# A change to a kernel

A Trainium2 kernel in raw Bass. Each change is traced through the code before it is run; then its result is given, and at the end why.

## The inputs

From the reference program:

~~~python
D_MODEL = 1024
BATCH = 1
SEQ = 256
DEPTH = 1
CHUNK = 64
LEFT_CHUNKS = 8
BAND = LEFT_CHUNKS + 1
N_HEADS = 16
HEAD_DIM = 64
D_ATTN = N_HEADS * HEAD_DIM
MAX_REL = 128
D_RNN = D_MODEL
N_RG_BLOCKS = 16
RG_BLOCK = D_RNN // N_RG_BLOCKS
CONV_W = 4
RG_C = 8.0
D_FF = ((8 * D_MODEL // 3 + 255) // 256) * 256
IN_COLS = 3 * D_ATTN + 2 * D_RNN + 2 * D_MODEL
EPS = 1e-6
NEG_INF = -1e30
DEPTH_2 = 2
N_MIXERS = 2
DN_HEADS = 8
DN_HEAD_DIM = 128
DN_DIM = DN_HEADS * DN_HEAD_DIM
DN_CONV = 4
DN_CHUNK = 64
DN_IN = 4 * DN_DIM + 2 * DN_HEADS
MB_HEADS = 8
MB_HEAD_DIM = D_MODEL // MB_HEADS
MB_DIM = MB_HEADS * MB_HEAD_DIM
MB_BLOCK = 256
MB_TOPK = 3
MB_QCHUNK = 16
D_FF_2 = 4 * D_MODEL
RMS_EPS = 1e-6
N_DN_LAYERS = (DEPTH_2 + 1) // 2
N_MB_LAYERS = DEPTH_2 // 2
_drawn_inputs = setup_inputs
def setup_inputs(seed=0):
    out = dict(first_inputs(seed))
    for name, value in second_inputs(seed + 1).items():
        if name != "x":
            out[name + "_2"] = value
    return out
def setup_inputs(seed=0):
    import zlib
    import numpy as np
    out = dict(_drawn_inputs(seed))
    spreads = {}
    factors = {'b_merge': 32.961,
     'conv_b': 2.708,
     'b_rg_r': 59.542,
     'b_rg_i': 39.567,
     'mix_norm_g_2': 2.701,
     'dn_out_norm_g_2': 5.394,
     'final_norm_g_2': 7.711,
     'mlp_norm_g_2': 8.0}
    for name, (base, spread) in spreads.items():
        noise = np.random.default_rng([zlib.crc32(name.encode()), seed]).standard_normal(out[name].shape)
        drawn = base * np.exp(spread * noise) if base else spread * noise
        out[name] = __import__('jax').numpy.asarray(drawn.astype(out[name].dtype))
    for name, factor in factors.items():
        out[name] = (out[name] * factor).astype(out[name].dtype)
    return out
~~~

## The kernel

This version passes the check below. Parts that the changes do not touch are left out, as marked.

~~~python
from contextlib import ExitStack
import concourse.bass as bass
from concourse import mybir
F32 = mybir.dt.float32
F32R = mybir.dt.float32r
ALU = mybir.AluOpType
ACT = mybir.ActivationFunctionType
AX_X = mybir.AxisListType.X
P = 128
D = 1024
TOK = 256
KB = D // P
TT = TOK // P
SLOTS = 3
CW = 2048
NCOL = CW // KB
KROWS = CW // D
FF1 = 2816
FF2 = 4096
# ... lines 20 to 26 stand in the diff
]
TOTAL = sum(n for _, n in SEGMENTS)
VECTORS = [
    ("norm_mix_g", 8), ("b_merge", 16), ("conv_w", 32), ("conv_b", 8), ("b_rg_r", 8),
    ("b_rg_i", 8), ("rg_lambda", 8), ("norm_ffn_g", 8), ("final_norm_g", 8),
# ... lines 32 to 37 left out
        self.name, self.first, self.n = name, first, n
def plan():
    out, at = {}, 0
# ... lines 41 to 44 left out
class Step:
    def __init__(self, seg, j, i):
        self.seg, self.j, self.i = seg, j, i
        self.base = seg.first + j
        self.slot = self.base % SLOTS
    def _plus(self, n, per):
        return n if self.i is None else self.i * per + n
    @property
    def rel(self):
        return self._plus(self.j, SLOTS)
    def rel_at(self, off):
        return self._plus(self.j + off, SLOTS)
    def count(self, off=0):
        return self._plus(self.base + 1 + off, SLOTS)
    def local(self, off=0, per=1):
        return self._plus((self.j + 1) * per + off, SLOTS * per)
    def uses(self, ahead=0, per=1):
        return self._plus(((self.base + ahead) // SLOTS + 1) * per, per)
def steps(eng, seg, body, head=0, tail=0):
    for j in range(head):
        body(Step(seg, j, None))
    turns = (seg.n - head - tail) // SLOTS
    at = head
    if turns >= 2:
        with eng.Fori(0, turns, 1) as i:
            for j in range(SLOTS):
                body(Step(seg, head + j, i))
        at += turns * SLOTS
    for j in range(at, seg.n):
        body(Step(seg, j, None))
class Chain:
    def __init__(self, sem):
        self.sem, self.n = sem, 0
    def __call__(self, ins):
        self.n += 1
        ins.then_inc(self.sem, 1)
        return self.n
    def wait(self, eng, n=None):
        eng.wait_ge(self.sem, self.n if n is None else n)
def build(nc, a):
    seg = plan()
    K1 = 1024
    base = -(-nc.sbuf_base // 64) * 64
    def sb(name, shape, dt, kib):
        return nc.alloc_sbuf_tensor_at(name, shape, dt, offset=base + int(kib * K1) // 32 * 32)
    RC = sb("RC", [P, 4], F32, 111.3)
# ... lines 91 to 93 left out
    Z = 111.75
# ... lines 95 to 97 left out
    H = sb("H", [P, KB, TOK], F32, 72)
    XH = sb("XH", [P, KB, TOK], F32R, 80)
    XL = sb("XL", [P, KB, TOK], F32R, 88)
# ... lines 101 to 107 stand in the diff
    TAP = sb("TAP", [P, 1, TOK], F32, 107)
    RSTD = sb("RSTD", [P, TOK], F32, 108)
    WBA = sb("WBA", [P, KB, 16], F32, 109)
    EPSC = sb("EPSC", [P, 1], F32, 109.5)
    SP8 = sb("SP8", [P, 8], F32, 109.6)
    NSP8 = sb("NSP8", [P, 8], F32, 109.7)
# ... lines 114 to 118 left out
    SMALL = sb("SMALL", [P, 6, 16], F32, 110.3)
# ... lines 120 to 122 left out
    BETA = sb("BETA", [P, 16], F32, 111)
    BEG = sb("BEG", [P, 8], F32, 111.1)
    LAST = sb("LAST", [P, 8], F32, 111.2)
# ... lines 126 to 145 stand in the diff
    HL = sb("HL", [P, 32, TOK], F32R, Z + 32)
    SG = sb("SG", [P, SLOTS, 512], F32, Z + 64)
    HP = sb("HP", [P, SLOTS, 512], F32, Z + 70)
# ... lines 149 to 175 left out
    ext_dram = nc.dram_tensor("bias_rows", [16, 384], F32, kind="Internal").ap()
    vec_at, at = {}, 0
    for name, n in VECTORS:
        vec_at[name] = at
        at += n
    def vec(name, j):
        return VEC[:, bass.ds(j + vec_at[name], 1)]
    with ExitStack() as ctx:
        PS = ctx.enter_context(nc.psum_tensor("PS", [P, 8, 512], F32))
# ... lines 185 to 188 left out
        hi_done = sem("hi_done")
        lo_done = sem("lo_done")
# ... lines 191 to 197 stand in the diff
          dve pool sg_done hp_done hh_done hl_done tap0 tap1 tap2 tap3 tapped silu_done ba_done beta_done
          ey_done g_ready gc_sum gc_done sm_ready l2sq l2sum l2sd rnc unit_rows l2done b_done b_read dt_ready
# ... lines 200 to 203 left out
        s_ = type("Sems", (), s)
        block = ctx.enter_context(nc.Block())
        def cols(w, c0, n=NCOL):
            return w.rearrange("(k p) n -> p k n", p=P)[:, :, bass.ds(c0, n)]
# ... lines 208 to 215 stand in the diff
            if name == "mv":
                return cols(a["mb_w_in"], rel * NCOL + 2048)
            if name == "mq":
                return cols(a["mb_w_in"], (rel % 2) * D + (rel // 2) * NCOL)
            if name in ("u0", "u1"):
                return cols(a["mlp_w_up"][int(name[1])], rel * NCOL)
            if name in ("w0", "w1"):
                return rows(a["mlp_w_down"][int(name[1])], rel * KROWS)
# ... lines 224 to 227 left out
        def fetch(eng, st):
            if st.i is not None or st.base >= SLOTS:
                eng.wait_ge(lo_done, st.count(-SLOTS))
            name = st.seg.name
            k = KROWS if name in ("fo", "w0", "w1") else KB
            dst = RAW[:, st.slot, :].rearrange("p (k n) -> p k n", k=k)
            eng.dma_start(dst, source(name, st.rel)).then_inc(raw_in[st.slot], 16)
# ... lines 235 to 238 left out
        def split_hi(act, st, ahead="next"):
            n = ahead_of(st) if ahead == "next" else ahead
            if n is None:
                return
            k = slot_of(st, n)
            act.wait_ge(raw_in[k], st.uses(n, 16))
            if st.i is not None or st.base + n >= SLOTS:
                act.wait_ge(mm_done, st.count(n - SLOTS))
            act.activation(WH[:, k], RAW[:, k], ACT.Copy).then_inc(hi_done, 1)
        def split_lo(dve, st, ahead="next"):
            n = ahead_of(st) if ahead == "next" else ahead
            if n is None:
                return
            k = slot_of(st, n)
            dve.wait_ge(hi_done, st.count(n))
            dve.tensor_tensor(WL[:, k], RAW[:, k], WH[:, k].bitcast(F32), ALU.subtract).then_inc(lo_done, 1)
# ... lines 255 to 261 left out
        def multiply(pe, st, xh, xl, pieces=None, tokens_out=False, between=None):
            pe.wait_ge(lo_done, st.count())
            bank_free(pe, st)
            h = WH[:, st.slot].rearrange("p (k n) -> p k n", k=KB)
            l = WL[:, st.slot].rearrange("p (k n) -> p k n", k=KB)
            for b in range(2):
                if b and between:
                    between()
                out = PS[:, st.slot, b * TOK:(b + 1) * TOK]
                part = slice(b * P, b * P + P)
                for k in range(KB):
                    if pieces is not None and b == 0 and k % 2 == 0:
                        pe.wait_ge(pieces[0], pieces[1] + k // 2 + 1)
                    if tokens_out:
                        mm = product_t(pe, out, xh[:, k, part], xl[:, k, part], h[:, k], l[:, k], k == 0, k == KB - 1)
                    else:
                        mm = product(pe, out, h[:, k, part], l[:, k, part], xh[:, k], xl[:, k], k == 0, k == KB - 1)
            mm.then_inc(mm_done, 1)
# ... lines 280 to 283 left out
        def multiply_rows(pe, st, ready):
# ... lines 285 to 288 left out
            first = st.i is None and st.j == 0
# ... lines 290 to 308 left out
        FINAL = 6
# ... lines 310 to 331 left out
        def norm_high(act, m, p, squares=squares):
            wait_h(act, m, p)
            if m != FINAL:
                for j in (2 * p, 2 * p + 1):
                    ins = act.activation(XH[:, j], H[:, j], ACT.Copy, scale=weight(m, j))
# ... lines 337 to 339 left out
        def norm_low(dve, m, p):
            dve.wait_ge(s_.xh_ready, 4 * m + p + 1)
            for j in (2 * p, 2 * p + 1):
                ins = dve.scalar_tensor_tensor(out=XL[:, j], in0=H[:, j], scalar=weight(m, j), in1=XH[:, j].bitcast(F32),
# ... lines 344 to 371 left out
        def norm_root(act, m):
            act.wait_ge(s_.sum_done, m + 1)
            if m == 2:
                act.activation(SDC[:, 0:2], PS[:, 4, 0:4].rearrange("p (c x) -> p c x", x=2)[:, :, 0], ACT.Sqrt,
                               bias=EPSC[:], scale=1.0 / D).then_inc(s_.sd_done, 1)
                act.wait_ge(s_.second_in, 1)
                act.activation(SDC[:, 2:4], SDC[:, 2:4], ACT.Sqrt, bias=EPSC[:], scale=1.0 / D).then_inc(s_.sd_done, 1)
            elif m == FINAL:
                act.activation(RH[:], PS[:, 4, 0:TOK], ACT.Sqrt, bias=EPSC[:], scale=1.0 / D).then_inc(s_.sd_done, 1)
            else:
                act.activation(SDC[:, 0:2], PS[:, 4, 0:2], ACT.Sqrt, bias=EPSC[:], scale=1.0 / D).then_inc(s_.sd_done, 1)
# ... lines 383 to 392 left out
        def norm_scale(dve, ch, m):
# ... lines 394 to 407 left out
            else:
                dve.wait_ge(s_.sd_done, m + 1 + (m > 2))
                dve.reciprocal(RC[:, 0:2], SDC[:, 0:2]).then_inc(s_.rc_ready, 1)
                dve.wait_ge(s_.rows_ready, m + 1)
            ch(dve.tensor_copy(RSTD[:], PS[:, 5, 0:TOK]))
            ch.wait(dve)
            if m in (3, 5):
                ch(dve.tensor_tensor(RSTD[:], RSTD[:], RSTD[:], ALU.mult))
                ch.wait(dve)
        def by_rows(n):
            return RSTD[:, None, :].to_broadcast([P, n, TOK])
        def scale_rows(dve, sg, m):
            for b in range(4):
                if b < 3:
                    dve.wait_ge(s_.rows_done, 3 * h4_no[sg.name] - 2 + b)
                else:
                    dve.wait_ge(mm_done, sg.first + sg.n)
# ... lines 425 to 431 left out
        def add_rows(pool, sg):
            for b in range(4):
                pool.wait_ge(s_.rows_scaled, 4 * h4_no[sg.name] - 3 + b)
                hb = H[:, 2 * b:2 * b + 2, :]
                ins = pool.tensor_tensor(hb, hb, XN[:, 2 * b:2 * b + 2, :], ALU.add)
                if b < SLOTS:
                    ins.then_inc(freed[b], sum(1 for c in range(sg.first, sg.first + sg.n) if c % SLOTS == b))
                else:
                    ins.then_inc(s_.h4, 1)
        SCALE = {False: 64.0 ** -0.5, True: 128.0 ** -0.5}
        OUTB = (7, 3, 4, 7)
        def heads(n):
            for e in range(2):
                if n < 8:
                    rows_, j = slice(64 * e, 64 * e + 64), n
                    yield 2 * n + e, QK[rows_, j], QK[rows_, 8 + j], slice((2 * n + e) * 64, (2 * n + e) * 64 + 64), PS[rows_, 7, 0:TOK]
# ... lines 448 to 453 stand in the diff
                mm = pe.matmul(PS[:, 3 + e, P:384], q[:, P:TOK], k[:, 0:TOK], start=True, stop=True)
            mm.then_inc(s_.scored, 1)
        def attn_shift(dve, ch, n):
# ... lines 457 to 468 left out
            for e in range(2):
                for t, w in ((0, P), (1, TOK)):
                    ch.wait(dve, ch.n - 3)
                    ch(dve.tensor_reduce(out=NMX[:, 2 * e + t:2 * e + t + 1], in_=PR[:, e, P * t:P * t + w],
                                         axis=AX_X, op=ALU.max))
            ch.wait(dve)
            dve.tensor_scalar(NMX[:], NMX[:], -SCALE[True] if moba else -1.0, None, ALU.mult).then_inc(s_.shifted, 1)
        def attn_exp(act, n):
            act.wait_ge(s_.shifted, n + 1)
            for e in range(2):
                for t, w in ((0, P), (1, TOK)):
                    i = 2 * e + t
                    pr = PR[:, e, P * t:P * t + w]
                    act.activation(pr, pr, ACT.Exp, bias=NMX[:, i:i + 1], scale=SCALE[True] if n >= 8 else 1.0,
                                   accum_out=SUM[:, i:i + 1]).then_inc(s_.exped, 1)
        def attn_scale(dve, ch, n):
            dve.wait_ge(s_.exped, 4 * n + 4)
            ch(dve.reciprocal(RSUM[:], SUM[:]))
            ch.wait(dve)
            for e in range(2):
                for t, w in ((0, P), (1, TOK)):
                    pr = PR[:, e, P * t:P * t + w]
                    dve.tensor_scalar(pr, pr, RSUM[:, 2 * e + t:2 * e + t + 1], None, ALU.mult).then_inc(s_.scaled, 1)
        def attn_turn(pe, n):
            pe.wait_ge(s_.scaled, 4 * n + 4)
            if n:
                pe.wait_ge(s_.pt_ready, 2 * n)
            for e in range(2):
                for b in range(3):
                    mm = pe.transpose(PS[:, 5 + e, P * b:P * b + P], PR[:, e, P * b:P * b + P], IDENT[:])
            mm.then_inc(s_.turned, 1)
        def turned_to(n):
            return PT if n < 8 else PTM[:, n - 8]
        def attn_pt(act, n):
            act.wait_ge(s_.turned, n + 1)
            for e in range(2):
                act.activation(turned_to(n)[:, e], PS[:, 5 + e, 0:384], ACT.Copy).then_inc(s_.pt_ready, 1)
        def attn_pv(pe, n):
            pe.wait_ge(s_.pt_ready, 2 * n + 2)
            if n in (9, 10):
                pe.wait_ge(s_.shifted, 12)
            elif n:
# ... lines 511 to 519 stand in the diff
                return slice(n, n + 1), PS[:, 7, 0:TOK].rearrange("p (c t) -> p c t", c=1)
            return slice(2 * (n - 8), 2 * (n - 8) + 2), PS[:, OUTB[n - 8], :].rearrange("p (c t) -> p c t", c=2)
        def attn_oh(act, n):
            act.wait_ge(s_.pv_done, n + 1)
            b, ps = out_blocks(n)
            act.activation(OH[:, b], ps, ACT.Copy).then_inc(s_.oh_done, 1)
        def attn_ol(dve, n):
            dve.wait_ge(s_.oh_done, n + 1)
            b, ps = out_blocks(n)
            dve.tensor_tensor(OL[:, b], ps, OH[:, b].bitcast(F32), ALU.subtract).then_inc(s_.ol_done, 1)
# ... lines 530 to 532 left out
        def moba_step(t):
            return Step(seg["mq"], t, None) if t < 8 else Step(seg["mv"], t - 8, None)
        def two(ap):
            return ap.rearrange("p (c t) -> p c t", c=2)
        def bank(st):
            return two(PS[:, st.slot, :])
        @block.sync
        def _(sp):
# ... lines 541 to 547 stand in the diff
            sp.wait_ge(s_.out_done, 64)
        @block.gpsimd
        def _(pool):
            pc = Chain(s_.pool)
            pc(pool.memset(ONES[:], 1.0))
            pool.memset(EPSC[:], EPS).then_inc(s_.const, 1)
# ... lines 554 to 565 stand in the diff
            pool.wait_ge(s_.row_in, 48)
            fg, g3 = vec_at["final_norm_g"], vec_at["mix_norm_g_2"]
            pc(pool.memset(W2[:, :, 0:1], 1.0))
            pc(pool.tensor_tensor(W2[:, :, 1], VEC[:, fg:fg + KB], VEC[:, fg:fg + KB], ALU.mult))
            pc(pool.tensor_tensor(G23[:], VEC[:, fg:fg + KB], VEC[:, g3:g3 + KB], ALU.mult))
            pc.wait(pool)
            pool.tensor_tensor(WBA[:], WBA[:], G23[:, :, None].to_broadcast([P, KB, 16]), ALU.mult).then_inc(s_.prep, 1)
            norm_add(pool, pc, 0)
            iot = nc.alloc_sbuf_tensor_at("IOT", [P, TOK], mybir.dt.int32, offset=base + int((Z + 89) * K1))
            pc(pool.iota(iot[:], pattern=[[1, TOK]], base=-P, channel_multiplier=-1))
            pc.wait(pool)
            pc(pool.tensor_copy(NALI[:], iot[:]))
# ... lines 578 to 589 stand in the diff
                    pc.wait(pool)
                    pc(pool.tensor_scalar(TAP[:, 0], XR[:, j, t:t + TOK], vec("conv_w", 8 * t + j), 1.0, ALU.mult, ALU.mult))
                    pc.wait(pool)
                    ins = pool.tensor_tensor(XN[:, j], XN[:, j], TAP[:, 0], ALU.add)
                    if t < 3:
                        pc(ins)
# ... lines 596 to 606 stand in the diff
            pool.wait_ge(s_.gl_done, 1)
            for p in range(4):
# ... lines 609 to 614 stand in the diff
            pc(pool.memset(LM[:], 1.0))
            pc.wait(pool)
            pc(pool.affine_select(out=TRI[:], in_=TRI[:], compare_op=ALU.is_ge, fill=0.0, base=0,
                                  pattern=[[1, P]], channel_multiplier=-1))
            pc(pool.affine_select(out=NEGL[:], in_=NEGL[:], compare_op=ALU.is_gt, fill=NEG, base=0,
                                  pattern=[[-1, P]], channel_multiplier=1))
            pc(pool.affine_select(out=NEGU[:], in_=NEGU[:], compare_op=ALU.is_ge, fill=NEG, base=0,
                                  pattern=[[1, P]], channel_multiplier=-1))
            for l in range(7):
# ... lines 624 to 626 left out
                pc.wait(pool)
                pc(pool.affine_select(out=m[:, :, 0, :], in_=m[:, :, 0, :], compare_op=ALU.is_ge, fill=0.0, base=-w,
                                      pattern=[[-2 * w, P // (2 * w)], [0, w]], channel_multiplier=1))
                pc.wait(pool)
                pc(pool.affine_select(out=m[:, :, 0, :], in_=m[:, :, 0, :], compare_op=ALU.is_ge, fill=0.0, base=2 * w - 1,
                                      pattern=[[2 * w, P // (2 * w)], [0, w]], channel_multiplier=-1))
            norm_add(pool, pc, 1)
            add_rows(pool, seg["fo"])
            pool.wait_ge(mm_done, seg["fo"].first + seg["fo"].n)
            pc.wait(pool)
            pool.memset(UQ[:, :, 0:3], 0.0).then_inc(s_.uq_zero, 1)
            def last_tap(st):
                w = VEC[:, bass.ds(st.rel_at(-1) * 2 + vec_at["dn_conv_w_2"] + 72, 2), None].to_broadcast([P, 2, TOK])
                y = QKV[:, bass.ds(st.rel_at(-1) * 2, 2), :]
                pool.wait_ge(freed[slot_of(st, -1)], st.uses(-1))
                if st.i is not None or st.j > 1:
                    pool.wait_ge(s_.tapped, st.local(-2))
                pool.tensor_tensor(TAP2[:], UQ[:, bass.ds(st.rel_at(-1) * 2, 2), 3:TOK + 3], w, ALU.mult).then_inc(s_.tap3, 1)
# ... lines 645 to 649 left out
            for g in range(4):
                am = AM[:, 4 * g:4 * g + 4]
                pool.wait_ge(s_.d_done, 2 * g + 1)
                pool.tensor_tensor(am, am, BETA[:, 4 * g:4 * g + 4, None].to_broadcast([P, 4, P]), ALU.mult).then_inc(s_.ab_done, 1)
# ... lines 654 to 659 left out
            for l in range(7):
                for g in range(4):
# ... lines 662 to 669 left out
                    pool.tensor_tensor(CM[:, 4 * g:4 * g + 4], AM[:, 4 * g:4 * g + 4],
                                       LM[:, l, None, :].to_broadcast([P, 4, P]), ALU.mult).then_inc(s_.c_done, 1)
            pool.wait_ge(s_.zs_done, 4)
            pool.tensor_scalar(ZS[:], ZS[:], vec("dn_out_norm_g_2", 0), 1.0, ALU.mult, ALU.mult).then_inc(s_.zg_done, 1)
# ... lines 674 to 678 left out
        def hidden_hi(act, st, width):
            k = slot_of(st, -1)
            act.activation(hid(HH, st, width), HP[:, k, 0:width * TOK].rearrange("p (c t) -> p c t", c=width),
                           ACT.Copy).then_inc(s_.hh_done, 1)
# ... lines 683 to 690 left out
        def silu_ready(act, st):
            act.wait_ge(freed[slot_of(st, -1)], st.uses(-1))
# ... lines 693 to 697 left out
        def _(act):
            act.dma_start(VEC[:], a["vectors"]).then_inc(s_.vec_in, 16)
            act.dma_start(EXT[:, 127:384], a["rel_reversed"]).then_inc(s_.tab_in, 16)
            act.dma_start(AROW[:], a["dn_a_log"].partition_broadcast(P)).then_inc(s_.row_in, 16)
# ... lines 702 to 708 stand in the diff
            for p in range(4):
                squares(act, 0, p)
            split_hi(act, first, 1)
            act.wait_ge(s_.wri_zero, 1)
# ... lines 713 to 715 left out
                    act.dma_start(WRI[64 * e:64 * e + 64, r, :, 64 * e:64 * e + 64],
                                  a[w].rearrange("(j e) d f -> e d j f", e=2)[e]).then_inc(s_.wri_in, 16)
# ... lines 718 to 743 stand in the diff
                act.wait_ge(s_.gates_done, 2 * j + 1)
                act.activation(RR[:, j], RR[:, j], ACT.Exp, scale=NSP8[:, j:j + 1]).then_inc(s_.ea_done, 1)
# ... lines 746 to 775 stand in the diff
            def mix_high(p):
                act.wait_ge(s_.mix_ready, p + 1)
                act.activation(OH[:, 2 * p:2 * p + 2], MIX[:, 2 * p:2 * p + 2], ACT.Copy).then_inc(s_.mh_done, 1)
            for st in (Step(seg["ro"], j, None) for j in range(4)):
                split_hi(act, st)
# ... lines 781 to 790 left out
            def gate(st):
# ... lines 792 to 799 left out
                act.activation(SG[:, st.slot, 0:TOK], SG[:, st.slot, 0:TOK], ACT.Silu).then_inc(s_.sg_done, 1)
# ... lines 801 to 814 left out
            def tap0(st):
                for b in range(2):
                    blk = st.rel_at(-1) * 2 + b
                    act.activation(QKV[:, bass.ds(blk, 1), :], UQ[:, bass.ds(blk, 1), 0:TOK], ACT.Copy,
                                   scale=vec("dn_conv_w_2", blk)).then_inc(s_.tap0, 1)
# ... lines 820 to 822 left out
            def dq(st):
# ... lines 824 to 830 left out
                if st.i is None and st.j == 1:
                    act.wait_ge(s_.ba_done, 1)
                    for c in range(TT):
                        act.activation(BETA[:, 8 * c:8 * c + 8], PS[:, 3, 256 + 16 * c:264 + 16 * c], ACT.Sigmoid,
                                       scale=RC[:, c:c + 1]).then_inc(s_.beta_done, 1)
# ... lines 836 to 929 left out
        def _(dve):
            ch = Chain(s_.dve)
            def softplus(n, ready):
                v = [SMALL[:, i, 0:n] for i in range(6)]
                ch.wait(dve)
                dve.scalar_tensor_tensor(out=v[1], in0=v[0], scalar=-1.0, in1=v[0], op0=ALU.mult, op1=ALU.max).then_inc(s_.ey_done, 1)
                dve.wait_ge(s_.sm_ready, ready)
                ch(dve.tensor_scalar(v[2], v[1], 2.0, None, ALU.add))
                ch.wait(dve)
                ch(dve.reciprocal(v[2], v[2]))
                ch.wait(dve)
                ch(dve.tensor_tensor(v[2], v[2], v[1], ALU.mult))
                ch.wait(dve)
                ch(dve.tensor_tensor(v[3], v[2], v[2], ALU.mult))
                ch.wait(dve)
                ch(dve.tensor_scalar(v[4], v[3], 1.0 / 17, None, ALU.mult))
                for k in range(7, 0, -1):
                    ch.wait(dve)
                    ch(dve.scalar_tensor_tensor(out=v[4], in0=v[4], scalar=1.0 / (2 * k + 1), in1=v[3], op0=ALU.add, op1=ALU.mult))
                ch.wait(dve)
                ch(dve.scalar_tensor_tensor(out=v[4], in0=v[4], scalar=1.0, in1=v[2], op0=ALU.add, op1=ALU.mult))
                ch(dve.tensor_scalar(v[5], v[0], 0.0, None, ALU.max))
                ch.wait(dve)
                ch(dve.scalar_tensor_tensor(out=v[5], in0=v[4], scalar=2.0, in1=v[5], op0=ALU.mult, op1=ALU.add))
                ch.wait(dve)
                return v[5]
            def read_out(st, out, by=None):
# ... lines 957 to 994 stand in the diff
                dve.wait_ge(s_.th_done, 4 * h + 4)
                ch(dve.tensor_tensor(MU[:, hb], RR[:, hb], RR[:, hb], ALU.mult))
                ch.wait(dve)
                dve.scalar_tensor_tensor(out=MU[:, hb], in0=MU[:, hb], scalar=1.0, in1=TH[:, hb], op0=ALU.add,
                                         op1=ALU.mult).then_inc(s_.mu_ready, 1)
            def scan(h):
# ... lines 1001 to 1025 stand in the diff
                dve.tensor_tensor(XL[:, blk], XN[:, blk], XH[:, blk].bitcast(F32), ALU.subtract).then_inc(s_.y_done, 1)
            def mix_lo(p):
                blk = slice(2 * p, 2 * p + 2)
                dve.wait_ge(s_.mh_done, p + 1)
                dve.tensor_tensor(OL[:, blk], MIX[:, blk], OH[:, blk].bitcast(F32), ALU.subtract).then_inc(s_.ml_done, 1)
            for st in (Step(seg["ro"], j, None) for j in range(4)):
                blk = slice(2 * st.j, 2 * st.j + 2)
                split_lo(dve, st)
                if st.j:
                    mix_lo(st.j - 1)
                dve.wait_ge(mm_done, st.count())
                dve.tensor_tensor(MU[:, blk], bank(st), GAB[:, 8 + 2 * st.j:10 + 2 * st.j], ALU.mult).then_inc(freed[st.slot], 1)
                dve.wait_ge(freed[st.slot], st.base // SLOTS + 1)
                dve.tensor_tensor(MIX[:, blk], MIX[:, blk], MU[:, blk], ALU.add).then_inc(s_.mix_ready, 1)
            mix_lo(3)
            def residual(name, m):
                for st in (Step(seg[name], j, None) for j in range(4)):
# ... lines 1043 to 1046 left out
                    dve.wait_ge(mm_done, st.count())
                    dve.tensor_tensor(hb, hb, bank(st), ALU.add).then_inc(freed[st.slot], 1)
# ... lines 1049 to 1054 left out
            def up(st):
# ... lines 1056 to 1060 left out
                dve.wait_ge(mm_done, st.count())
                dve.tensor_tensor(SG[:, st.slot, 0:TOK], PS[:, st.slot, 0:TOK], RSTD[:], ALU.mult).then_inc(s_.sg_in, 1)
                dve.wait_ge(s_.sg_done, st.local())
                dve.tensor_tensor(HP[:, st.slot, 0:TOK], PS[:, st.slot, TOK:512], SG[:, st.slot, 0:TOK], ALU.mult).then_inc(freed[st.slot], 1)
# ... lines 1065 to 1084 left out
            def dq(st):
# ... lines 1086 to 1088 left out
                if st.i is None and st.j == 1:
# ... lines 1090 to 1093 left out
                    sp = softplus(16, 3)
# ... lines 1095 to 1243 left out
            dve.wait_ge(s_.sd_done, FINAL + 2)
            ch(dve.reciprocal(RSTD[:], RH[:]))
            ch.wait(dve)
            for p in range(4):
                for j in (2 * p, 2 * p + 1):
                    ins = dve.scalar_tensor_tensor(out=XN[:, j], in0=H[:, j], scalar=weight(FINAL, j), in1=RSTD[:],
                                                   op0=ALU.mult, op1=ALU.mult)
                ins.then_inc(s_.xout, 1)
        @block.tensor
        def _(pe):
            def times_x(m, tokens_out=False):
                def body(st):
                    if st.i is not None:
                        return multiply(pe, st, XH, XL, None, tokens_out)
                    multiply(pe, st, XH, XL, None if st.j else (s_.xl_ready, 4 * m), tokens_out,
# ... lines 1259 to 1299 stand in the diff
            steps(pe, seg["wo"], lambda st: multiply(pe, st, OH, OL, (s_.ml_done, 0) if st.j == 0 else None))
            steps(pe, seg["fi"], times_x(1), head=2)
            banks_free(pe, seg["fo"])
            steps(pe, seg["fo"], lambda st: multiply_rows(pe, st, st.local(0, 2)), head=1, tail=1)
            def four(b):
                return PS[:, b, :].rearrange("p (n i) -> p n i", n=4)
            def rows_of(t, first, b):
# ... lines 1307 to 1538 left out
~~~

## The check

Each version is built for the chip and then run in the instruction-level simulator with its race detector on. The run must end, and the outputs must be finite and agree with the reference within bounds. A version can fail by a data race, a semaphore race, a deadlock, NaN or inf, wrong values, a read of memory that it has not written, or a refusal by the build. The simulator fills memory that was never written with NaN and refuses most reads of bytes that still belong to an earlier tile.

## Change 1, to the kernel above

~~~diff
--- before.py
+++ after.py
@@ -20,7 +20,7 @@
 NEG = -1.0e30
 EPS = 1e-6
 SEGMENTS = [
-    ("qk", 8), ("v", 4), ("xg", 8), ("gab", 8), ("ao", 4), ("ro", 4), ("wo", 4),
+    ("xr", 4), ("qk", 8), ("v", 4), ("gr", 4), ("gab", 8), ("ao", 4), ("ro", 4), ("wo", 4),
     ("fi", FF1 // P), ("fo", FF1 // P // KROWS),
     ("dq", 12), ("dz", 4), ("do", 4), ("u0", 16), ("w0", 16),
     ("mq", 8), ("mv", 4), ("mo", 4), ("u1", 16), ("w1", 16),
@@ -101,7 +101,6 @@
     XN = sb("XN", [P, KB, TOK], F32, 96)
     VEC = sb("VEC", [P, NVEC], F32, 104)
     IDENT = sb("IDENT", [P, P], F32, 105)
-    FLIP = sb("FLIP", [P, P], F32, Z + 88.25)
     ONES = sb("ONES", [P, P], F32, 105.5)
     NALI = sb("NALI", [P, TOK], F32, 106)
     RH = sb("RH", [P, TOK], F32, 107)
@@ -126,20 +125,19 @@
     QK = sb("QK", [P, 16, TOK], F32, Z + 0)
     VT = sb("VT", [P, TT, D], F32, Z + 16)
     BIAS = sb("BIAS", [P, 16, TOK], F32, Z + 24)
-    BREV = sb("BREV", [P, 16, TOK], F32, Z + 40)
-    OH = sb("OH", [P, KB, TOK], F32R, Z + 40)
-    OL = sb("OL", [P, KB, TOK], F32R, Z + 48)
+    OH = sb("OH", [P, KB, TOK], F32R, Z + 64.25)
+    OL = sb("OL", [P, KB, TOK], F32R, Z + 72.25)
     XR = sb("XR", [P, KB, TOK + 3], F32, Z + 56)
-    GR = sb("GR", [P, KB, TOK], F32, Z + 64.25)
+    GR = sb("GR", [P, KB, TOK], F32, Z + 56)
     WRI = sb("WRI", [P, 2, KB, P], F32, Z + 72.25)
-    PR = sb("PR", [P, 2, 384], F32, Z + 80.25)
+    PR = sb("PR", [P, 2, 384], F32, Z + 88.25)
     PTM = sb("PTM", [P, 4, 2, 384], F32, Z + 24)
-    PT = sb("PT", [P, 2, 384], F32, Z + 83.25)
-    EXT = sb("EXT", [16, 384], F32, Z + 86.25)
-    GAB = sb("GAB", [P, 16, TOK], F32, Z + 0)
-    RR = sb("RR", [P, KB, TOK], F32, Z + 24)
-    RI = sb("RI", [P, KB, TOK], F32, Z + 32)
-    TH = sb("TH", [P, KB, TOK], F32, Z + 56)
+    PT = sb("PT", [P, 2, 384], F32, Z + 91.25)
+    EXT = sb("EXT", [16, 384], F32, Z + 80.25)
+    GAB = sb("GAB", [P, 16, TOK], F32, Z + 40)
+    RR = sb("RR", [P, KB, TOK], F32, Z + 40)
+    RI = sb("RI", [P, KB, TOK], F32, Z + 48)
+    TH = sb("TH", [P, KB, TOK], F32, Z + 64.25)
     MIX = sb("MIX", [P, KB, TOK], F32, Z + 16)
     MU = sb("MU", [P, KB, TOK], F32, Z + 80.25)
     HH = sb("HH", [P, 32, TOK], F32R, Z + 0)
@@ -191,7 +189,7 @@
         mm_done = sem("mm_done")
         freed = [sem(f"freed{s}") for s in range(SLOTS)]
         names = """rows_scaled vec_in wri_in kq_done tr_done on2 tab_in ext_ready ext_out bias_in row_in out_done const wri_zero
-          flip_ready bias_masked bias_turned bias_ready sq_done sq_added sum_done sd_done second_in rc_ready
+          bias_masked sq_done sq_added sum_done sd_done second_in rc_ready
           rows_ready rh_ready xh_ready xl_ready rows_done h4 h2 prep gab_done sg_in zs_done xout scored
           shifted exped scaled turned pt_ready pv_done oh_done ol_done conv_done rg_done gates_done th_done
           ea_done mu_ready rt_done ri_done scanned gl_done hs_ready yh_done y_done mix_ready mh_done ml_done
@@ -208,8 +206,8 @@
         def rows(w, r0):
             return w.rearrange("(k p) n -> p k n", p=P)[:, bass.ds(r0, KROWS), :]
         def source(name, rel):
-            if name in ("qk", "v", "xg", "gab"):
-                first = {"qk": 0, "v": 2048, "xg": 3072, "gab": 5120}[name]
+            if name in ("xr", "qk", "v", "gr", "gab"):
+                first = {"xr": 3072, "qk": 0, "v": 2048, "gr": 4096, "gab": 5120}[name]
                 return cols(a["w_in"], rel * NCOL + first)
             if name == "dq" or name == "dz":
                 return cols(a["dn_w_in"], rel * NCOL + (3072 if name == "dz" else 0))
@@ -448,6 +446,8 @@
                 else:
                     h = 2 * (n - 8) + e
                     yield h, QK[:, h], QK[:, 8 + h], slice(h * P, h * P + P), PS[:, OUTB[n - 8], e * TOK:(e + 1) * TOK]
+        def queries(ap, n):
+            return ap[:, ::-1] if n < 8 else ap
         def attn_scores(pe, n):
             for e, (_, q, k, _, _) in enumerate(heads(n)):
                 pe.matmul(PS[:, 3 + e, 0:P], q[:, 0:P], k[:, 0:P], start=True, stop=True)
@@ -511,9 +511,10 @@
                 pe.wait_ge(s_.ol_done, 9 if n == 11 else n)
             for e, (_, _, _, vc, out) in enumerate(heads(n)):
                 pt = turned_to(n)
-                pe.matmul(out[:, 0:P], VT[:, 0, vc], pt[:, e, 0:P], start=True, stop=True, skip_group_check=True)
-                pe.matmul(out[:, P:TOK], VT[:, 0, vc], pt[:, e, P:TOK], start=True, stop=False, skip_group_check=True)
-                mm = pe.matmul(out[:, P:TOK], VT[:, 1, vc], pt[:, e, TOK:384], start=False, stop=True, skip_group_check=True)
+                first, past, own = (queries(pt[:, e, P * b:P * b + P], n) for b in range(3))
+                pe.matmul(out[:, 0:P], VT[:, 0, vc], first, start=True, stop=True, skip_group_check=True)
+                pe.matmul(out[:, P:TOK], VT[:, 0, vc], past, start=True, stop=False, skip_group_check=True)
+                mm = pe.matmul(out[:, P:TOK], VT[:, 1, vc], own, start=False, stop=True, skip_group_check=True)
             mm.then_inc(s_.pv_done, 1)
         def out_blocks(n):
             if n < 8:
@@ -541,7 +542,7 @@
             for p in range(4):
                 sp.dma_start(H[:, 2 * p:2 * p + 2], a["x"].rearrange("(j p) t -> p j t", p=P)[:, 2 * p:2 * p + 2]).then_inc(x_in[p], 16)
             for name, n in SEGMENTS:
-                steps(sp, seg[name], lambda st: fetch(sp, st), head=SLOTS if name == "qk" else 0)
+                steps(sp, seg[name], lambda st: fetch(sp, st), head=SLOTS if name == "xr" else 0)
             for p in range(4):
                 sp.wait_ge(s_.xout, p + 1)
                 sp.dma_start(a["out"].rearrange("(j p) t -> p j t", p=P)[:, 2 * p:2 * p + 2], XN[:, 2 * p:2 * p + 2]).then_inc(s_.out_done, 16)
@@ -554,12 +555,9 @@
             pc(pool.memset(WRI[:], 0.0))
             pool.memset(XR[:, :, 0:3], 0.0).then_inc(s_.wri_zero, 1)
             pc(pool.memset(IDENT[:], 0.0))
-            pc(pool.memset(FLIP[:], 0.0))
             pc.wait(pool)
             pool.affine_select(out=IDENT[:], in_=IDENT[:], compare_op=ALU.not_equal, fill=1.0, base=0,
                                pattern=[[-1, P]], channel_multiplier=1).then_inc(s_.const, 1)
-            pool.affine_select(out=FLIP[:], in_=FLIP[:], compare_op=ALU.not_equal, fill=1.0, base=1 - P,
-                               pattern=[[1, P]], channel_multiplier=1).then_inc(s_.flip_ready, 1)
             pool.wait_ge(s_.tab_in, 16)
             pool.tensor_copy(EXT[:, 0:127], EXT[:, 127:128].to_broadcast([16, 127])).then_inc(s_.ext_ready, 1)
             pool.wait_ge(s_.vec_in, 16)
@@ -578,12 +576,9 @@
             pc.wait(pool)
             pool.affine_select(out=NALI[:], in_=NALI[:], compare_op=ALU.is_ge, fill=NEG, base=P,
                                pattern=[[-1, TOK]], channel_multiplier=1).then_inc(s_.const, 1)
-            pool.wait_ge(s_.bias_in, 16)
-            pool.wait_ge(s_.const, 3)
-            pool.memset(BREV[64:P, :, 192:TOK], NEG).then_inc(s_.bias_masked, 1)
             for j in range(KB):
                 if j % 2 == 0:
-                    c = seg["xg"].first + j // 2
+                    c = seg["xr"].first + j // 2
                     pool.wait_ge(freed[c % SLOTS], c // SLOTS + 1)
                 pc(pool.tensor_scalar(XN[:, j], XR[:, j, 0:TOK], vec("conv_w", j), vec("conv_b", j), ALU.mult, ALU.add))
                 for t in range(1, 4):
@@ -596,11 +591,14 @@
                     else:
                         ins.then_inc(s_.conv_done, 1)
                         pool.wait_ge(s_.conv_done, j + 1)
+            pool.wait_ge(s_.bias_in, 16)
+            pool.memset(BIAS[64:P, :, 192:TOK], NEG).then_inc(s_.bias_masked, 1)
+            pool.wait_ge(s_.bias_masked, 1)
+            for j in range(KB):
+                pool.wait_ge(s_.gates_done, 2 * j + 2)
+                pc(pool.tensor_tensor(RI[:, j], RI[:, j], XN[:, j], ALU.mult))
+            pc.wait(pool)
             for h in range(2):
-                for j in range(4 * h, 4 * h + 4):
-                    pool.wait_ge(s_.gates_done, 2 * j + 2)
-                    pc(pool.tensor_tensor(RI[:, j], RI[:, j], XN[:, j], ALU.mult))
-                pc.wait(pool)
                 pool.wait_ge(s_.rt_done, h + 1)
                 hb = slice(4 * h, 4 * h + 4)
                 pool.tensor_tensor(RI[:, hb], RI[:, hb], MU[:, hb], ALU.mult).then_inc(s_.ri_done, 1)
@@ -609,6 +607,7 @@
                 pool.wait_ge(s_.scanned, 2 * p + 2)
                 blk = slice(2 * p, 2 * p + 2)
                 pool.tensor_tensor(XN[:, blk], XN[:, blk], GR[:, blk], ALU.mult).then_inc(s_.hs_ready, 1)
+            pool.wait_ge(s_.pv_done, 8)
             pc(pool.memset(TRI[:], 1.0))
             pc(pool.memset(NEGL[:], 0.0))
             pc(pool.memset(NEGU[:], 0.0))
@@ -702,7 +701,7 @@
             act.dma_start(DTB[:], a["dn_dt_bias"].partition_broadcast(P)).then_inc(s_.row_in, 16)
             act.dma_start(WBA[:], cols(a["dn_w_in"], 4096, 16)).then_inc(s_.row_in, 16)
             act.wait_ge(s_.vec_in, 16)
-            first = Step(seg["qk"], 0, None)
+            first = Step(seg["xr"], 0, None)
             for p in range(4):
                 norm_high(act, 0, p, squares=False)
             split_hi(act, first, 0)
@@ -718,26 +717,7 @@
             act.wait_ge(s_.ext_ready, 1)
             act.dma_start(ext_dram, EXT[:]).then_inc(s_.ext_out, 16)
             act.wait_ge(s_.ext_out, 16)
-            act.dma_start(BREV[:], bass.AP(tensor=ext_dram.tensor, offset=0, ap=[[1, P], [384, 16], [1, TOK]])).then_inc(s_.bias_in, 16)
-            def qk(st):
-                split_hi(act, st)
-                if st.i is None and st.j == 0:
-                    act.wait_ge(s_.const, 1)
-                    norm_root(act, 0)
-                if st.i is None and st.j == 2:
-                    act.wait_ge(s_.ey_done, 1)
-                    act.activation(SMALL[:, 1, 0:8], SMALL[:, 1, 0:8], ACT.Exp, scale=-1.0).then_inc(s_.sm_ready, 1)
-                    for n in range(8):
-                        act.wait_ge(s_.bias_turned, n + 1)
-                        act.activation(BIAS[:, 2 * n:2 * n + 2], two(PS[:, 6 + n % 2, :]), ACT.Copy).then_inc(s_.bias_ready, 1)
-            steps(act, seg["qk"], qk, head=SLOTS)
-            steps(act, seg["v"], lambda st: split_hi(act, st))
-            for st in (Step(seg["xg"], j, None) for j in range(8)):
-                split_hi(act, st)
-                attn_exp(act, st.j)
-                if st.j:
-                    attn_oh(act, st.j - 1)
-                attn_pt(act, st.j)
+            act.dma_start(BIAS[:], bass.AP(tensor=ext_dram.tensor, offset=0, ap=[[1, P], [384, 16], [1, TOK]])).then_inc(s_.bias_in, 16)
             def sigmoid(out, ps, bias):
                 return act.activation(out, ps, ACT.Sigmoid, bias=bias)
             def decay(j):
@@ -746,30 +726,53 @@
             def root(h):
                 act.wait_ge(s_.mu_ready, h + 1)
                 act.activation(MU[:, 4 * h:4 * h + 4], MU[:, 4 * h:4 * h + 4], ACT.Sqrt).then_inc(s_.rt_done, 1)
-            for st in (Step(seg["gab"], j, None) for j in range(8)):
-                j = st.j
-                split_hi(act, st)
-                if j == 0:
-                    attn_oh(act, 7)
-                    act.activation(GR[:], GR[:], ACT.Gelu_apprx_tanh).then_inc(s_.gl_done, 1)
-                if j == 5:
-                    for b in range(4):
-                        decay(b)
+            def gate_pair(j):
                 act.wait_ge(s_.rg_done, j + 1)
                 sigmoid(RR[:, j], PS[:, 3 + j % 2, 0:TOK], vec("b_rg_r", j)).then_inc(s_.gates_done, 1)
                 sigmoid(RI[:, j], PS[:, 3 + j % 2, TOK:512], vec("b_rg_i", j)).then_inc(s_.gates_done, 1)
-                act.wait_ge(freed[st.slot], st.uses())
-                sigmoid(GAB[:, 2 * j], GAB[:, 2 * j], vec("b_merge", 2 * j))
-                sigmoid(GAB[:, 2 * j + 1], GAB[:, 2 * j + 1], vec("b_merge", 2 * j + 1)).then_inc(s_.gab_done, 1)
                 act.wait_ge(s_.gates_done, 2 * j + 1)
                 act.activation(TH[:, j], RR[:, j], ACT.Tanh, scale=SP8[:, j:j + 1]).then_inc(s_.th_done, 1)
+            def merge_gate(c):
+                st = Step(seg["gab"], c, None)
+                act.wait_ge(freed[st.slot], st.uses())
+                for j in (2 * c, 2 * c + 1):
+                    ins = sigmoid(GAB[:, j], GAB[:, j], vec("b_merge", j))
+                ins.then_inc(s_.gab_done, 1)
+            for st in (Step(seg["xr"], j, None) for j in range(4)):
+                split_hi(act, st)
+                if st.j == 0:
+                    act.wait_ge(s_.const, 1)
+                    norm_root(act, 0)
+                if st.j == 2:
+                    act.wait_ge(s_.ey_done, 1)
+                    act.activation(SMALL[:, 1, 0:8], SMALL[:, 1, 0:8], ACT.Exp, scale=-1.0).then_inc(s_.sm_ready, 1)
+            for st in (Step(seg["qk"], j, None) for j in range(8)):
+                split_hi(act, st)
+                gate_pair(st.j)
+            for st in (Step(seg["v"], j, None) for j in range(4)):
+                split_hi(act, st)
+                if st.j == 0:
+                    for b in range(8):
+                        decay(b)
+                if st.j == 1:
+                    root(0)
+                    root(1)
+            for st in (Step(seg["gr"] if j < 4 else seg["gab"], j % 4, None) for j in range(8)):
+                n = st.j if st.seg is seg["gr"] else st.j + 4
+                split_hi(act, st)
+                attn_exp(act, n)
+                if n:
+                    attn_oh(act, n - 1)
+                attn_pt(act, n)
+            for st in (Step(seg["gab"], j, None) for j in range(4, 8)):
+                split_hi(act, st)
+                if st.j == 4:
+                    attn_oh(act, 7)
+                    act.activation(GR[:], GR[:], ACT.Gelu_apprx_tanh).then_inc(s_.gl_done, 1)
+                merge_gate(2 * st.j - 8)
+                merge_gate(2 * st.j - 7)
             for st in (Step(seg["ao"], j, None) for j in range(4)):
                 split_hi(act, st)
-                if st.j == 0:
-                    for b in range(4, 8):
-                        decay(b)
-                    root(0)
-                    root(1)
             for p in range(4):
                 act.wait_ge(s_.hs_ready, p + 1)
                 act.activation(XH[:, 2 * p:2 * p + 2], XN[:, 2 * p:2 * p + 2], ACT.Copy).then_inc(s_.yh_done, 1)
@@ -957,38 +960,11 @@
                 dve.wait_ge(mm_done, st.count())
                 dve.tensor_tensor(out, bank(st), by_rows(2) if by is None else by, ALU.mult).then_inc(freed[st.slot], 1)
             dve.wait_ge(s_.vec_in, 16)
-            first = Step(seg["qk"], 0, None)
+            first = Step(seg["xr"], 0, None)
             for p in range(4):
                 norm_low(dve, 0, p)
             split_lo(dve, first, 0)
             split_lo(dve, first, 1)
-            def qk(st):
-                split_lo(dve, st)
-                if st.i is None and st.j == 0:
-                    norm_scale(dve, ch, 0)
-                read_out(st, QK[:, bass.ds(st.rel * 2, 2), :])
-                if st.i is None and st.j == 1:
-                    lam = vec_at["rg_lambda"]
-                    ch(dve.tensor_scalar(SMALL[:, 0, 0:8], VEC[:, lam:lam + 8], -1.0, None, ALU.mult))
-                    sp = softplus(8, 1)
-                    ch(dve.tensor_scalar(SP8[:], sp, 8.0, None, ALU.mult))
-                    ch(dve.tensor_scalar(NSP8[:], sp, -8.0, None, ALU.mult))
-            steps(dve, seg["qk"], qk, head=SLOTS)
-            def read_v(st):
-                read_out(st, VT[:, :, bass.ds(st.rel * NCOL, NCOL)], RC[:, 0:2, None].to_broadcast([P, TT, NCOL]))
-            def v(st):
-                split_lo(dve, st)
-                read_v(st)
-            steps(dve, seg["v"], v)
-            dve.wait_ge(s_.bias_ready, 8)
-            for st in (Step(seg["xg"], j, None) for j in range(8)):
-                j = st.j
-                attn_shift(dve, ch, j)
-                split_lo(dve, st)
-                attn_scale(dve, ch, j)
-                read_out(st, XR[:, 2 * j:2 * j + 2, 3:TOK + 3] if j < 4 else GR[:, 2 * j - 8:2 * j - 6])
-                if j:
-                    attn_ol(dve, j - 1)
             def one_less_square(h):
                 hb = slice(4 * h, 4 * h + 4)
                 dve.wait_ge(s_.ea_done, 4 * h + 4)
@@ -1001,25 +977,60 @@
                 dve.wait_ge(s_.ri_done, h + 1)
                 for b in range(4 * h, 4 * h + 4):
                     dve.tensor_tensor_scan(XN[:, b], RR[:, b], RI[:, b], 0.0, ALU.mult, ALU.add).then_inc(s_.scanned, 1)
-            for st in (Step(seg["gab"], j, None) for j in range(8)):
+            def tiles(ap):
+                return ap.rearrange("p c (b t) -> p c b t", b=TT)
+            def read_v(st):
+                read_out(st, VT[:, :, bass.ds(st.rel * NCOL, NCOL)], RC[:, 0:2, None].to_broadcast([P, TT, NCOL]))
+            for st in (Step(seg["xr"], j, None) for j in range(4)):
                 split_lo(dve, st)
                 if st.j == 0:
+                    norm_scale(dve, ch, 0)
+                    dve.wait_ge(s_.wri_zero, 1)
+                read_out(st, XR[:, 2 * st.j:2 * st.j + 2, 3:TOK + 3])
+                if st.j == 1:
+                    lam = vec_at["rg_lambda"]
+                    ch(dve.tensor_scalar(SMALL[:, 0, 0:8], VEC[:, lam:lam + 8], -1.0, None, ALU.mult))
+                    sp = softplus(8, 1)
+                    ch(dve.tensor_scalar(SP8[:], sp, 8.0, None, ALU.mult))
+                    ch(dve.tensor_scalar(NSP8[:], sp, -8.0, None, ALU.mult))
+            for st in (Step(seg["qk"], j, None) for j in range(8)):
+                split_lo(dve, st)
+                dve.wait_ge(mm_done, st.count())
+                out = tiles(QK[:, 2 * st.j:2 * st.j + 2])
+                if st.j < 4:
+                    out = out[:, :, :, ::-1]
+                rows_ = tiles(by_rows(2))
+                dve.tensor_tensor(out, tiles(bank(st)), rows_, ALU.mult).then_inc(freed[st.slot], 1)
+            for st in (Step(seg["v"], j, None) for j in range(4)):
+                split_lo(dve, st)
+                if st.j == 1:
+                    one_less_square(0)
+                    one_less_square(1)
+                read_v(st)
+                if st.j == 3:
+                    scan(0)
+            dve.wait_ge(s_.bias_masked, 1)
+            for st in (Step(seg["gr"] if j < 4 else seg["gab"], j % 4, None) for j in range(8)):
+                n = st.j if st.seg is seg["gr"] else st.j + 4
+                attn_shift(dve, ch, n)
+                split_lo(dve, st)
+                attn_scale(dve, ch, n)
+                read_out(st, GR[:, 2 * n:2 * n + 2] if n < 4 else GAB[:, 2 * n - 8:2 * n - 6])
+                if n:
+                    attn_ol(dve, n - 1)
+                if n == 1:
+                    scan(1)
+            for st in (Step(seg["gab"], j, None) for j in range(4, 8)):
+                split_lo(dve, st)
+                if st.j == 4:
                     attn_ol(dve, 7)
-                dve.wait_ge(mm_done, st.count())
-                dve.tensor_tensor(GAB[:, 2 * st.j:2 * st.j + 2], bank(st), by_rows(2), ALU.mult).then_inc(freed[st.slot], 1)
-                if st.j == 5:
-                    one_less_square(0)
+                read_out(st, GAB[:, 2 * st.j:2 * st.j + 2])
             for st in (Step(seg["ao"], j, None) for j in range(4)):
                 j = st.j
                 split_lo(dve, st)
                 dve.wait_ge(mm_done, st.count())
                 dve.wait_ge(s_.gab_done, 8)
                 dve.tensor_tensor(MIX[:, 2 * j:2 * j + 2], bank(st), GAB[:, 2 * j:2 * j + 2], ALU.mult).then_inc(freed[st.slot], 1)
-                if j == 0:
-                    one_less_square(1)
-                if j == 1:
-                    scan(0)
-                    scan(1)
             for p in range(4):
                 blk = slice(2 * p, 2 * p + 2)
                 dve.wait_ge(s_.yh_done, p + 1)
@@ -1259,41 +1270,37 @@
                              between=lambda: norm_point(pe, m, 2 * st.j))
                     norm_point(pe, m, 2 * st.j + 1)
                 return body
-            def qk(st):
-                if st.i is None and st.j == 1:
+            for st in (Step(seg["xr"], j, None) for j in range(4)):
+                if st.j == 1:
                     pe.wait_ge(s_.const, 2)
                 times_x(0)(st)
-                if st.i is None and st.j == 2:
-                    pe.wait_ge(s_.bias_masked, 1)
-                    pe.wait_ge(s_.flip_ready, 1)
-                    for n in range(8):
-                        if n >= 2:
-                            pe.wait_ge(s_.bias_ready, n - 1)
-                        pe.matmul(two(PS[:, 6 + n % 2, :]), FLIP[:], BREV[:, 2 * n:2 * n + 2], start=True, stop=True).then_inc(s_.bias_turned, 1)
-            steps(pe, seg["qk"], qk, head=SLOTS)
-            steps(pe, seg["v"], lambda st: multiply(pe, st, XH, XL, tokens_out=True))
-            c = seg["xg"].first - 1
-            pe.wait_ge(freed[c % SLOTS], c // SLOTS + 1)
-            attn_scores(pe, 0)
-            for st in (Step(seg["xg"], j, None) for j in range(8)):
-                multiply(pe, st, XH, XL)
-                if st.j:
-                    attn_pv(pe, st.j - 1)
-                attn_turn(pe, st.j)
-                if st.j < 7:
-                    attn_scores(pe, st.j + 1)
             pe.wait_ge(s_.wri_in, 64)
-            for st in (Step(seg["gab"], j, None) for j in range(8)):
+            for st in (Step(seg["qk"], j, None) for j in range(8)):
                 j = st.j
                 multiply(pe, st, XH, XL)
-                if j == 0:
-                    attn_pv(pe, 7)
                 pe.wait_ge(s_.conv_done, j + 1)
                 if j >= 2:
                     pe.wait_ge(s_.gates_done, 2 * j - 2)
                 for r in range(2):
                     mm = pe.matmul(PS[:, 3 + j % 2, r * TOK:(r + 1) * TOK], WRI[:, r, j], XN[:, j], start=True, stop=True)
                 mm.then_inc(s_.rg_done, 1)
+            steps(pe, seg["v"], lambda st: multiply(pe, st, XH, XL, tokens_out=True))
+            c = seg["gr"].first - 1
+            pe.wait_ge(freed[c % SLOTS], c // SLOTS + 1)
+            pe.wait_ge(s_.gates_done, 16)
+            attn_scores(pe, 0)
+            for st in (Step(seg["gr"] if j < 4 else seg["gab"], j % 4, None) for j in range(8)):
+                n = st.j if st.seg is seg["gr"] else st.j + 4
+                multiply(pe, st, XH, XL)
+                if n:
+                    attn_pv(pe, n - 1)
+                attn_turn(pe, n)
+                if n < 7:
+                    attn_scores(pe, n + 1)
+            for st in (Step(seg["gab"], j, None) for j in range(4, 8)):
+                multiply(pe, st, XH, XL)
+                if st.j == 4:
+                    attn_pv(pe, 7)
             pe.wait_ge(s_.ol_done, 8)
             steps(pe, seg["ao"], lambda st: multiply(pe, st, OH, OL))
             steps(pe, seg["ro"], lambda st: multiply(pe, st, XH, XL, (s_.y_done, 0) if st.j == 0 else None))
~~~

### Trace

1. Hunks in order.
 - `SEGMENTS`: `xg` 8 is split into `xr` 4 (first) and `gr` 4 (after `v`). The sum up to `gab` stays 4+8+4+4+8 = 28.
 - Layout: `FLIP` and `BREV` go. OH/OL move to Z+64.25/72.25, GR to Z+56 (over XR), PR/PT to Z+88.25/91.25, EXT to Z+80.25, GAB to Z+40 (over RR Z+40 and RI Z+48), TH to Z+64.25.
 - Semaphores `flip_ready`, `bias_turned`, `bias_ready` go.
 - `source`: columns 3072 for `xr`, 4096 for `gr`.
 - `queries`, `attn_pv`: PT is read backwards for n < 8.
 - sync: head only for `xr`.
 - pool: no FLIP; mask on BIAS after the convolution; all eight RI products before the halves; new `pv_done` 8 wait before TRI.
 - act: BIAS loaded directly; gates under `qk`, decay and root under `v`, attention under `gr` and the first half of `gab`, merge gates later.
 - dve and pe: the same regrouping, with Q written reversed.

2. Segment arithmetic. Bases: xr 0, qk 4, v 12, gr 16, gab 20, ao 28. Slots are base % 3. Later segments keep their bases. In sync, `qk` now has head 0 and 8//3 = 2 turns, so it becomes a `Fori`. There `count(-SLOTS)` is i*3 + base + 1 - 3; for i=0, j=0 it is 2, the release of chunk 1, which shares slot 1 with chunk 4. `rel` = i*3+j feeds `rel * NCOL + first`, an expression the old `xg` loop already formed. Trips 6 and 7 are plain Python. Correct.

3. Reversed bias. Old: FLIP made BIAS[i] = BREV[127-i]. New: BIAS[p,h,t] = ext[h, p+t], and score partition p holds query 127-p, because `out = out[:, :, :, ::-1]` reverses each 128-token tile of blocks 0..7 (`st.j < 4`, two blocks each). Query 127-p needs old BIAS[127-p] = BREV[p], which is the new BIAS[p]. The mask on `BIAS[64:P, :, 192:TOK]` is the old BREV mask, so it still hits queries 0..63 against the second chunk. The highest DRAM element read is 127+15*384+255 = 6142, below 6144.

4. Undoing the reversal. The transpose puts score partition p in PT column p. `queries(pt[:, e, P * b:P * b + P], n)` reverses each of the three blocks (q0/k0, q1/k0, q1/k1) separately, so column c is query c again. Keys are not reversed, so VT's partitions match. n >= 8 leaves the AP alone. Is NALI used unflipped for n < 8? The lines of `attn_shift` are left out; NALI's select masks keys later than the query, while the BIAS mask admits later keys inside a chunk, so NALI fits only the other attention.

5. Operand legality. The DVE output has free dims c, b, t = 2, 2, 128 with last step -1: three free dims, which the Trainium skill's page on DVE scalar operands gives as `s3s3d3_tt`'s limit. The input tile views have the same shape. The skill's VectorE page names step ±1 as a packing condition, so a negative step is a legal pattern there. For TensorE's moving operand the skill gives no limit on the sign. This slice is the least supported operand; nothing printed refuses it.

6. Start of `xr`. DVE st 0 does `norm_scale`, then waits `wri_zero`, then writes XR columns 3 onward and increments `freed[0]`. Pool waits `freed[c % SLOTS]` for c = 0,1,2,3 at values 1,1,1,2. Its zeros in columns 0:3 are ordered through DVE's wait. Could conv overwrite XN or TAP/RH while the norm still uses them? Conv starts after `freed`, which follows DVE's wait on `rows_ready`, after PE's sums and broadcast.

7. SP8. `gate_pair(0)` reads SP8 on act; its chain is `rg_done`, `conv_done`, `freed` of chunk 0, and that release precedes SP8. Is it a race? PE's `multiply` of chunk 4 also waits `lo_done` 5. DVE makes that split at xr j=2, after NSP8 at j=1, on a strict FIFO queue. Completion of a later instruction standing for earlier ones is what `norm_low` relies on, with one increment after two writes. Closed by `pe.wait_ge(lo_done, st.count())`.

8. Softplus handshake. DVE at xr j=1 increments `ey_done`, then waits `sm_ready` 1. Act at j=2 first runs `split_hi` for chunk 4, which needs `mm_done` 2 and its raw data, whose fetch needs `lo_done` 2. Both splits were made earlier; no cycle.

9. Gates. PE qk j waits `conv_done` j+1 and, from j=2, `gates_done` 2j-2, i.e. pair j-2 has left bank 3+j%2. Bank 4 held the norm sums, read before DVE's first `freed`. At j=7 the wait is 12. `attn_scores(0)` then waits `gates_done` 16 before reusing banks 3 and 4, and `freed[0]` at 15//3+1 = 6 for chunk 15, so QK and VT are written.

10. Decay, root, scan. Act at v j=0 does eight decays; at j=1 it splits first, then root waits `mu_ready`. DVE at v j=1 splits, waits `ea_done` 4 and 8, `th_done` 4 and 8, and increments `mu_ready`. Pool finishes RI*XN, then answers `rt_done` with `ri_done`. DVE's scan(0) at j=3 and scan(1) at n=1 wait 1 and 2. Nothing here needs a later DVE step.

11. Aliases.
 - GR over XR: first GR write at gr n=0 follows scan(0)'s `ri_done` 1, which follows pool's conv waits.
 - GAB over RR/RI: first write at n=4, after scan(1) at n=1, with DVE's `ch.wait`s on its own later increments in `attn_shift` between them; act's and pool's uses ended before `ri_done` 2.
 - OH over TH: act's first OH write, at n=1, follows `root(1)`'s `mu_ready` 2, after TH's last read.
 - OL over WRI: PE's last WRI read precedes `gates_done` 16, hence `ea_done` 8, which DVE waited for.
 - MU over EXT: act waited `ext_out` before any gate.
 - PR over IOT (Z+89): pool's `pc.wait(pool)` follows the IOT copy, before `bias_masked`, which DVE waits for.
 - SG/HP (Z+64..76) over OH/OL: written after `mm_done` of fi, later than wo on PE.
 XR ends at 56+8.094 = 64.094, below 64.25; MU ends at 88.25 where PR starts.

12. TRI, NEGL, NEGU, LM: their addresses are left out. The new `pool.wait_ge(s_.pv_done, 8)` orders them after PR and PT are dead. It cannot cycle: PE reaches `attn_pv(7)` at gab j=4 without needing anything that Pool signals after this wait.

13. Removed waits. `pool.wait_ge(s_.const, 3)` stood before the BREV mask; NALI's write still precedes pool's `bias_masked` increment, which DVE waits for. `bias_ready` is replaced by `bias_masked`, with `bias_in` 16 before the memset. No printed waiter on a removed name remains.

14. Tail of attention. Act gab j=4: `attn_oh(7)`, then gelu on GR; GR n=3 precedes the DVE increment `shifted` 5 that act waited for. `merge_gate` covers chunks 0..7 over j=4..7, each behind `freed[slot] >= uses()`; the last pair waits for DVE's j=6 and 7, whose splits are already made. `gab_done` reaches 8 before ao's product. MIX over VT starts after ao's `mm_done`, after PE's last read of VT.

15. Space: PT ends at 111.75+94.25 = 206 KiB = 210,944 bytes plus the base; 208 KiB is 212,992. The base is not printed.

16. Weighing. No ordering or value fault was found. The riskiest new access is GAB over RR/RI, closed by `if n == 1: scan(1)` ahead of the n=4 write with DVE's own `ch.wait`s between them. Remaining doubts are the negative-step moving operand, the base, and the left-out addresses. Forecast: the version should pass.

Verdict before the run: it passes the check (chance of passing: 77 in 100).

### Result

The version passed the check. It also gave the right result on a Trainium2 chip.

## Why change 1 passed

A near version failed with a data race:

~~~text
RaceCondition: Serialization hazard (Pool instruction with Q7 core 0 writing SBUF partitions 64-79 then Pool instruction with Q7 core 4 writing SBUF partitions 64-79): the earlier instruction is Pool instruction #80 and engine Pool is only synchronized with Pool instructions through #79 when the current instruction issues; two Q7 cores both reading, or both writing, the same 16 SBUF partitions at the same time can corrupt data and hang the Pool engine (seen on trn2 hardware). Make the Pool engine wait for the earlier instruction's completion before it issues the current one.
Earlier instruction:
[cut]
~~~

From that version to this one:

~~~diff
--- before.py
+++ after.py
@@ -594,4 +594,5 @@
             pool.wait_ge(s_.bias_in, 16)
             pool.memset(BIAS[64:P, :, 192:TOK], NEG).then_inc(s_.bias_masked, 1)
+            pool.wait_ge(s_.bias_masked, 1)
             for j in range(KB):
                 pool.wait_ge(s_.gates_done, 2 * j + 2)
~~~

The place that could most easily have broken is on the Pool queue. The change moves the mask to `BIAS[64:P, :, 192:TOK]`, an instruction that starts at partition 64, and puts it directly before the loop of `RI[:, j]` products, which start at partition 0.

By the message, Q7 cores are counted from the operand's start. So in the memset core 0 writes partitions 64-79, while in the next product core 4 writes them. Program order does not hold the cores to each other: the Trainium skill's GPSIMD page says consecutive Pool instructions are no barrier between cores, and the message adds that two cores writing the same 16 partitions at once can corrupt data and hang the engine. The bytes differ (BIAS against RI), but the partitions coincide, which is enough.

`pool.wait_ge(s_.bias_masked, 1)` makes Pool wait for the memset's own increment. Without it the near version was refused: Pool instruction #80 was unfinished, with Pool synchronized only through #79. The cut message does not print the pair, but the code gives it: the `conv_done` wait covers everything before the memset, the memset starts at partition 64 and the first `RI` product at 0, and the added line stands exactly between. The wait `gates_done` does not help: it is incremented by act, which does not wait for the mask.

On the other side, `pool.wait_ge(s_.conv_done, j + 1)` closes the last convolution before the memset.

The trace in hindsight. The forecast was right, but no step decided on the real risk. Step 13 names the memset's increment only as something DVE waits for; the wait on Pool itself, and the start partitions 64 and 0, are never examined. Step 16 ranks "GAB over RR/RI" as the riskiest access, which is ordered but is not where the near version broke.

Steps 4 and 12 say that lines of `attn_shift` and the addresses of TRI, NEGL, NEGU and LM are left out. Step 7 leans on completion of a later instruction standing for earlier ones. Step 15 could not include the base.

The pass settles, for the build and the simulator, the reversed moving operand and the space; the right result on the chip settles the operand there too.

To carry over. When a change moves a Pool instruction whose operand starts at a partition other than 0 next to one that starts at 0, check that Pool waits on the first one's own semaphore before issuing the second, even where the two touch different bytes.
